# A change to a kernel

A Trainium2 kernel in raw Bass. Each change is traced through the code before it is run; then its result is given, and at the end why.

## The inputs

From the reference program:

~~~python
D_MODEL = 1024
BATCH = 1
SEQ = 1024
DEPTH = 2
DEC_BATCH = 1
DEC_SEQ = 64
PAST_LEN = 1024
CHUNK = 64
D_MIX = D_MODEL
A_WIDTH = D_MIX // 2
A_BLOCKS = 8
A_BLOCK_W = A_WIDTH // A_BLOCKS
CONV_W = 4
LRU_C = 8.0
B_HEAD_DIM = 64
B_WIDTH = D_MIX // 4
B_HEADS = B_WIDTH // B_HEAD_DIM
IDX_HEADS = 8
IDX_DIM = 32
TOPK_MAX = 256
C_HALF = 32
C_HEAD_DIM = 2 * C_HALF
C_WIDTH = D_MIX // 4
C_HEADS = C_WIDTH // C_HEAD_DIM
Q_BLOCK = 128
EPS = 1e-6
IN_SIZES = (A_WIDTH, A_WIDTH, B_WIDTH, B_WIDTH, B_WIDTH, B_WIDTH, IDX_HEADS * IDX_DIM, IDX_DIM, IDX_HEADS,
            C_WIDTH, C_WIDTH, C_WIDTH, C_WIDTH)
D_IN = sum(IN_SIZES)
kernel_name = 'hybrid_rglru_dsa_diffattn_stream_step'
~~~

The reference program's inputs, by name, type and shape:

~~~text
x_prompt: float32 [1, 1024, 1024]
x_sample: float32 [1, 64, 1024]
cache_a_conv: float32 [2, 1, 3, 512]
state_a_h: float32 [2, 1, 512]
cache_b_k: float32 [2, 1, 1024, 4, 64]
cache_b_v: float32 [2, 1, 1024, 4, 64]
cache_b_kidx: float32 [2, 1, 1024, 32]
cache_c_k: float32 [2, 1, 1024, 4, 64]
cache_c_v: float32 [2, 1, 1024, 4, 64]
norm_pre: float32 [2, 1024]
norm_post: float32 [2, 1024]
w_in: float32 [2, 1024, 3368]
w_out: float32 [2, 1024, 1024]
a_conv_w: float32 [2, 4, 512]
a_conv_b: float32 [2, 512]
a_rg_w: float32 [2, 8, 64, 64]
a_rg_b: float32 [2, 512]
a_in_w: float32 [2, 8, 64, 64]
a_in_b: float32 [2, 512]
a_lambda: float32 [2, 512]
c_lam_q1: float32 [2, 32]
c_lam_k1: float32 [2, 32]
c_lam_q2: float32 [2, 32]
c_lam_k2: float32 [2, 32]
c_subln: float32 [2, 64]
~~~

## The kernel

This version passes the check below. Parts that the changes do not touch are left out, as marked.

~~~python
import concourse.bass as bass
from concourse import mybir
from contextlib import ExitStack
DEPTH = 2
P = 128
DM = 1024
KT = DM // P
NPR, NSA = 1024, 64
N = NPR + NSA
NT = 9
SAMPLE = NT - 1
PAST = 1024
AW = 512
AJ = AW // P
TAPS = 4
AXW = (TAPS - 1) + NPR + (TAPS - 1) + NSA
ACW = AXW - (TAPS - 1)
AS0 = NPR + TAPS - 1
HB, DB = 4, 64
HC, DC = 4, 64
CHALF = 32
HI, DI = 8, 32
TOPK = 256
EPS = 1e-6
LRU_C = 8.0
BW = 256
UW = 256
BANK = 512
LOWEST = -3.4028234663852886e38
MASKED = -1e30
UNITS = ["iq", "ik", "ax0", "ax1", "ag0", "ag1", "ck", "cq", "bk", "bq", "bv", "bg", "cv", "cg"]
RING = 2
C_CONVW, C_CONVB, C_RB, C_IB, C_LAM, C_BUF, C_H0 = 0, 16, 20, 24, 28, 32, 44
C_GPRE, C_INIT, C_LAMV, C_SUB = 48, 56, 58, 58 + 4 * CHALF
C_N = C_SUB + DC
def rows(t):
    return P if t < SAMPLE else NSA
def width(t):
# ... lines 39 to 50 stand in the diff
def schedule():
    units = [(t, kind, h) for t in ORDER for kind in "CB" for h in range(4)]
    steps = []
    per = 8
    waiting = []
    def qk(i):
        return [("qk", i, m) for m in range(2 if units[i][1] == "C" else 1)]
    steps += qk(0)
    for i, (t, kind, h) in enumerate(units):
# ... lines 60 to 71 left out
        if i % per == 1 and i >= per:
            steps.append(("ytr", i // per - 1))
            waiting.append(i // per - 1)
        if i > per * (ORDER.index(SAMPLE) + 1) + 2 and i % per in (3, 5, 7) and waiting:
            steps.append(("proj", waiting.pop(0)))
    steps.append(("pv", len(units) - 1))
    steps.append(("ytr", NT - 1))
    for n in waiting + [NT - 1]:
# ... lines 80 to 87 stand in the diff
TMG = [(0, 4), (4, 8), (8, 9)]
# ... lines 89 to 95 stand in the diff
    return -(-(-(-width(ATT[i][0]) // P)) // 4)
def build(nc, x0, w_in, acst, gate_w, npost, w_out, ckT, kidxT, vcache,
          y, o_k, o_ik, o_v, o_conv, o_h):
    f32, bf16, i32, u16 = mybir.dt.float32, mybir.dt.bfloat16, mybir.dt.int32, mybir.dt.uint16
    ALU = mybir.AluOpType
    ACT = mybir.ActivationFunctionType
# ... lines 102 to 118 stand in the diff
        ident = sb("ident", P)
# ... lines 120 to 125 stand in the diff
        kTc = r_xn[:, 0:4 * PAST].rearrange("p (c n) -> p c n", c=4)
        vc = r_xn[:, 4 * PAST:8 * PAST].rearrange("p (k n) -> p k n", k=8)
        wo = r_xn[:, 0:KT * DM].rearrange("p (k n) -> p k n", k=KT)
        qk = r_qk[:, :].rearrange("p (c n) -> p c n", c=8)
        QK0 = {"ck": 0, "cq": 2, "bk": 4, "bq": 6}
        vg = r_vg[:, :].rearrange("p (t n) -> p t n", t=NT)
        VG0 = {"bv": 0, "bg": 1, "cv": 2, "cg": 3}
        xt = [r_vg[:, b * DM:(b + 1) * DM] for b in range(2)]
        xs = [r_vg[:, (2 + b) * DM:(3 + b) * DM] for b in range(2)]
        xsq = r_vg[:, 4 * DM:5 * DM]
        rl = [r_vg[:, b * N:(b + 1) * N] for b in range(2)]
        ac = [r_vg[:, j * ACW:(j + 1) * ACW] for j in range(AJ)]
        tw = [r_vg[:, (AJ + j) * ACW:(AJ + j + 1) * ACW] for j in range(AJ)]
        tall = r_vg[:, AJ * ACW:2 * AJ * ACW]
# ... lines 140 to 148 stand in the diff
        eqn = r_ix[:, :].bitcast(u16)[:, SCW + N:SCW + 2 * N]
        sc = {t: r_sc[:, SC0[t]:SC0[t] + width(t)] for t in SCORED}
        ex = [r_sc[:, b * N:(b + 1) * N] for b in range(4)]
        ring = [r_w[:, b * KT * UW:(b + 1) * KT * UW].rearrange("p (k n) -> p k n", k=KT) for b in range(RING)]
# ... lines 153 to 155 left out
        mixsq = r_w[:, :].bitcast(bf16)[:, 2 * (2 * NT * P + 1024 + DC):2 * (2 * NT * P + 1024 + DC) + DM]
        wg = r_res[:, :].rearrange("p (j g n) -> p j g n", j=AJ, g=2)
        res = r_res
        ssx, rsx = sm[:, 0:NT], sm[:, 16:16 + NT]
# ... lines 160 to 166 stand in the diff
        negm = sm[:, 152:156]
        den = sm[:, 156:160]
        rden = sm[:, 160:164]
        mixc = sm[:, 164:166]
# ... lines 171 to 179 left out
        ps = ctx.enter_context(nc.psum_tensor("ps", [P, 8 * BANK], f32))
# ... lines 181 to 184 left out
        def sem(name):
            s = ctx.enter_context(nc.semaphore(name))
            SEMS.append(s)
            return s
        filled = [sem("filled_a"), sem("filled_b")]
        drained = [sem("drained_a"), sem("drained_b")]
        t_filled, t_drained = sem("t_filled"), sem("t_drained")
        o_filled, o_drained = sem("o_filled"), sem("o_drained")
        x_in = [sem("x_in0"), sem("x_in1")]
        cst_in, wg_zero, wg_in = sem("cst_in"), sem("wg_zero"), sem("wg_in")
        w_ready = [sem("w_ready0"), sem("w_ready1")]
        ikc_in = sem("ikc_in")
        ss_ready, rs_ready, xs_ready = sem("ss_ready"), sem("rs_ready"), sem("xs_ready")
        rl_used = sem("rl_used")
        pads = sem("pads")
# ... lines 200 to 206 stand in the diff
        hl_ready = sem("hl_ready")
        sel_ready = sem("sel_ready")
        lam_s, lam_e, lam_ready = sem("lam_s"), sem("lam_e"), sem("lam_ready")
        negm_ready, comb_ready = sem("negm_ready"), sem("comb_ready")
        yh_ready, y_ready = sem("yh_ready"), sem("y_ready")
        yT_ready = sem("yT_ready")
        sso_ready, rso_ready, res_ready = sem("sso_ready"), sem("rso_ready"), sem("res_ready")
# ... lines 214 to 226 stand in the diff
                nc.gpsimd.memset(diagm[:, :], 0.0).then_inc(setup, 1)
                nc.gpsimd.memset(mhalf[:, :], -0.5)
                nc.gpsimd.memset(chunk[:, :], 0.0).then_inc(setup, 1)
# ... lines 230 to 236 stand in the diff
            return slot_ap[SLOT[key] % 2][0:r, 0:w]
        def wait_filled(eng, key):
            n = SLOT[key]
            eng.wait_ge(filled[n % 2], n // 2 + 1)
        def wait_drained(eng, key):
            n = SLOT[key]
            eng.wait_ge(drained[n % 2], n // 2 + 1)
        def drains(ins, key):
            return ins.then_inc(drained[SLOT[key] % 2], 1)
        def tokens_ready(eng):
            wait_drained(eng, ("tm", UNITS[-1], 1))
            wait_drained(eng, ("tm", UNITS[-1], 2))
# ... lines 249 to 253 left out
        def evac_pT(eng, copy, i, g):
# ... lines 255 to 259 left out
            k0, k1 = 4 * g, min(4 * g + 4, w // P)
            src = tbank.rearrange("p (c n) -> p c n", c=4)
# ... lines 262 to 267 left out
        def combine(dve, link, i, f):
            t, kind, h = ATT[i]
# ... lines 270 to 276 left out
            if kind == "B":
                vec.reciprocal(rr[0], d[0]).then_inc(comb_ready, 1)
# ... lines 279 to 284 left out
            vec.scalar_tensor_tensor(e0, e1, cf, e0, ALU.mult, ALU.add).then_inc(comb_ready, 1)
        def divide(dve, i, link):
            t, kind, h = ATT[i]
# ... lines 288 to 302 left out
        with nc.Fori(0, DEPTH) as layer:
            with nc.Block() as block:
                @block.sync
                def _(sp):
                    def load_x(t):
# ... lines 308 to 313 stand in the diff
                            wait_filled(sp, UNIT_END[UNITS[u - RING]])
                        sp.dma_start(ring[u % RING], w_in[layer, u]).then_inc(w_ready[u % RING], 16)
                    load_x(0)
                    load_x(1)
                    sp.dma_start(cst[:, :], acst[layer]).then_inc(cst_in, 16)
                    load_unit(0)
                    load_unit(1)
                    for g in range(4):
                        sp.dma_start(ikc[DI * g:DI * (g + 1), :], kidxT[layer]).then_inc(ikc_in, 16)
                    for t in range(2, NT):
                        load_x(t)
                    sp.wait_ge(wg_zero, 1)
                    for half in range(2):
                        hp = slice(64 * half, 64 * half + 64)
                        sp.dma_start(wg[hp, :, :, 64 * half:64 * half + 64], gate_w[layer, half])\
# ... lines 329 to 336 stand in the diff
                    sp.dma_start(kTc, ckT[layer]).then_inc(kc_in, 16)
                    sp.dma_start(vc, vcache[layer]).then_inc(kc_in, 16)
                    sp.wait_ge(cvl_done, 1)
                    sp.dma_start(o_conv[layer], sm[:, 192:216]).then_inc(stored, 16)
                    sp.wait_ge(hl_ready, 1)
                    sp.dma_start(o_h[layer], sm[:, 184:192]).then_inc(stored, 16)
                    wait_drained(sp, ("fm", "bk", 0))
                    wait_drained(sp, ("fm", "bk", 1))
                    sp.dma_start(o_k[layer, :, 0:2, :], qk[:, 4:6, :]).then_inc(stored, 16)
                    sp.dma_start(o_k[layer, :, 2:4, :], qk[:, 0:2, :]).then_inc(stored, 16)
                    tokens_ready(sp)
                    for n, c in enumerate((0, 2)):
                        sp.dma_start(o_v[layer, n, 0:NPR].rearrange("(t p) n -> p t n", p=P),
                                     vg[:, 0:SAMPLE, c * BW:(c + 1) * BW]).then_inc(stored, 16)
                        sp.dma_start(o_v[layer, n, NPR:N], vg[0:NSA, SAMPLE, c * BW:(c + 1) * BW]).then_inc(stored, 16)
                    last = max(i for i, (t, _, _) in enumerate(ATT) if t == SAMPLE)
                    def finish(n):
                        t = ORDER[n]
                        r, r0 = rows(t), P * t
                        if n >= 1:
                            sp.wait_ge(res_ready, n)
                        sp.dma_start(xres[0:r, :], y[r0:r0 + r, :]).then_inc(xres_in, 16)
                    def store(n):
                        t = ORDER[n]
                        r, r0 = rows(t), P * t
                        sp.wait_ge(res_ready, n + 1)
                        sp.dma_start(y[r0:r0 + r, :], res[0:r, :]).then_inc(y_stored, 16)
                    finish(0)
                    sp.wait_ge(o_filled, last + 1)
                    sp.dma_start(wo, w_out[layer]).then_inc(wo_in, 16)
# ... lines 367 to 370 left out
                    sp.wait_ge(y_stored, 16 * NT)
                    sp.wait_ge(stored, 16 * 8)
                    sp.wait_ge(ik_stored, 16)
                @block.gpsimd
                def _(pool):
                    steps = [0]
                    def link(ins):
                        steps[0] += 1
                        ins.then_inc(pool_step, 1)
                        pool.wait_ge(pool_step, steps[0])
                    nc.gpsimd.memset(r_res[:, :], 0.0).then_inc(wg_zero, 1)
# ... lines 382 to 391 left out
                    wait_drained(pool, ("fm", "ax1", 0))
                    wait_drained(pool, ("fm", "ax1", 1))
                    for j in range(AJ):
                        nc.gpsimd.tensor_copy(cvl[:, j, 0, :], ax[j][:, NPR:NPR + 3])
                        ins = nc.gpsimd.tensor_copy(cvl[:, j, 1, :], ax[j][:, AXW - 3:AXW])
                    ins.then_inc(cvl_done, 1)
# ... lines 398 to 403 stand in the diff
                        nc.gpsimd.tensor_tensor(ac[j], ac[j], tw[j], ALU.mult).then_inc(u_ready, 1)
                    for j in range(AJ):
                        pool.wait_ge(h_ready, 2 * j + 2)
                        if j == 0:
                            wait_drained(pool, ("fm", "ag1", 0))
                            wait_drained(pool, ("fm", "ag1", 1))
# ... lines 410 to 416 stand in the diff
                                continue
                            n, r = s[1] // 8, rows(t)
                            yy = yt[n % 2]
                            pool.wait_ge(o_drained, s[1] + 1)
# ... lines 421 to 451 left out
                def _(act):
# ... lines 453 to 461 left out
                    nc.scalar.activation(lams[:, 2:4], lams[:, 0:2], ACT.Exp).then_inc(lam_e, 1)
                    act.wait_ge(sp_e, 1)
                    nc.scalar.activation(spt[:, 1, :], spt[:, 0, :], ACT.Exp, scale=-1.0).then_inc(sp_e, 1)
                    def evac_fm(u, s):
# ... lines 466 to 476 stand in the diff
                            return
                        elif u[:2] == "ag":
                            j = 2 * int(u[2]) + s
                            ins = nc.scalar.activation(ag[:, j, :], src, ACT.Silu)
                        else:
# ... lines 482 to 510 stand in the diff
                    for j in range(AJ):
                        b = 2 * (j % 2)
                        for g, dst in enumerate((tw[b], tw[b + 1])):
                            key = ("ga", j, g)
                            if j >= 2:
                                act.wait_ge(decay_done if g == 0 else gx_done, j - 1)
                            wait_filled(act, key)
                            bias = cst[:, (C_RB, C_IB)[g] + j:(C_RB, C_IB)[g] + j + 1]
                            drains(nc.scalar.activation(dst, on_slot(key, ACW), ACT.Sigmoid, bias=bias), key)
# ... lines 520 to 525 stand in the diff
                            evac_fm(u, s)
                    act.wait_ge(m2_ready, AJ)
                    nc.scalar.activation(tall, tall, ACT.Sqrt, scale=-1.0).then_inc(root_ready, 1)
                    for u in UNITS[8:10]:
                        for s in range(2):
                            evac_fm(u, s)
                    for u in UNITS[10:]:
                        for g, (t0, t1) in enumerate(TMG):
# ... lines 534 to 540 left out
                            src = on_slot(key, (t1 - t0) * BW, r).rearrange("p (t n) -> p t n", n=BW)
                            fn = ACT.Silu if u[1] == "g" else ACT.Copy
                            drains(nc.scalar.activation(vg[0:r, t0:t1, c:c + BW], src, fn), key)
                    act.wait_ge(sel_ready, len(SCORED))
                    nmap = 0
                    for s in STEPS:
                        if s[0] == "qk":
# ... lines 548 to 557 left out
                            drains(ins, s)
# ... lines 559 to 562 left out
                        elif s[0] == "ytr":
# ... lines 564 to 567 left out
                            src = tbank.rearrange("p (c n) -> p c n", c=4)[:, :, 0:r]
# ... lines 569 to 580 left out
                def _(dve):
                    steps = [0]
                    def link(ins):
                        steps[0] += 1
                        ins.then_inc(dve_step, 1)
                        dve.wait_ge(dve_step, steps[0])
                    vec = nc.vector
                    dve.wait_ge(cst_in, 16)
                    for q in range(2):
# ... lines 590 to 592 left out
                        vec.tensor_reduce(lams[:, q:q + 1], lamjunk[:, :], X, ALU.add).then_inc(lam_s, 1)
# ... lines 594 to 605 left out
                    for t in range(NT):
# ... lines 607 to 609 left out
                        wait_filled(dve, ("xt", t))
                        src = on_slot(("xt", t), DM).rearrange("p (k n) -> p k n", k=KT)[:, :, 0:r]
                        g = cst[:, C_GPRE:C_GPRE + KT].unsqueeze(2).to_broadcast([P, KT, r])
                        drains(vec.tensor_tensor(xnT[:, :, P * t:P * t + r], src, g, ALU.mult), ("xt", t))
                    dve.wait_ge(lam_e, 1)
                    link(vec.tensor_tensor(lamp, lams[:, 3:4], lams[:, 2:3], ALU.subtract))
                    vec.tensor_tensor(nlam, lamp, cst[:, C_INIT:C_INIT + 1], ALU.subtract).then_inc(lam_ready, 1)
                    dve.wait_ge(sp_e, 2)
                    e, q, s2, acc = spt[:, 1, :], spt[:, 0, :], spt[:, 2, :], spt[:, 3, :]
                    link(vec.tensor_scalar(q, e, 2.0, None, ALU.add))
                    link(vec.reciprocal(q, q))
                    link(vec.tensor_tensor(q, q, e, ALU.mult))
                    link(vec.tensor_tensor(s2, q, q, ALU.mult))
                    link(vec.tensor_scalar(acc, s2, 1.0 / 17, None, ALU.mult))
                    for k in (15, 13, 11, 9, 7, 5, 3):
                        link(vec.scalar_tensor_tensor(acc, acc, 1.0 / k, s2, ALU.add, ALU.mult))
# ... lines 626 to 632 stand in the diff
                    ins.then_inc(pads, 1)
                    vec.memset(cnt, 0.0)
                    vec.memset(den, 1.0)
                    wait_drained(dve, ("iw",))
                    n = 0
                    for t in SCORED:
                        r, w = rows(t), width(t)
                        for h in range(HI):
                            wait_drained(dve, ("ix", t, h))
                            src = rl[n % 2][0:r, 0:w]
# ... lines 643 to 660 left out
                    dve.wait_ge(ik_stored, 16)
# ... lines 662 to 667 left out
                    def search(rounds):
                        base = steps[0]
                        per = 4
                        with dve.Fori(0, rounds) as i:
                            vec.scalar_tensor_tensor(cb, v, bitv, smask, ALU.bitwise_or, ALU.bitwise_xor)\
                               .then_inc(dve_step, 1)
                            dve.wait_ge(dve_step, i * per + (base + 1))
                            count(cb.bitcast(f32), None).then_inc(dve_step, 1)
                            dve.wait_ge(dve_step, i * per + (base + 2))
                            vec.tensor_scalar(kb, cnt, float(TOPK), bitf, ALU.is_ge, ALU.mult).then_inc(dve_step, 1)
                            dve.wait_ge(dve_step, i * per + (base + 3))
# ... lines 679 to 681 left out
                            dve.wait_ge(dve_step, i * per + (base + 4))
# ... lines 683 to 685 left out
                    for j in range(AJ):
                        wait_drained(dve, ("fm", "ax%d" % (j // 2), j % 2))
                        wcol = [cst[:, C_CONVW + AJ * k + j:C_CONVW + AJ * k + j + 1] for k in range(TAPS)]
                        link(vec.tensor_scalar(ac[j], ax[j][:, 0:ACW], wcol[0], cst[:, C_CONVB + j:C_CONVB + j + 1],
                                               ALU.mult, ALU.add))
                        for k in range(1, TAPS):
                            ins = vec.scalar_tensor_tensor(ac[j], ax[j][:, k:k + ACW], wcol[k], ac[j], ALU.mult, ALU.add)
                            if k < TAPS - 1:
# ... lines 694 to 708 stand in the diff
                        q = ax[j][:, 0:ACW]
                        vec.scalar_tensor_tensor(tw[j], q, -2.0, q, ALU.add, ALU.mult).then_inc(m2_ready, 1)
                    for j in range(AJ):
                        q = ax[j][:, 0:ACW]
                        ins = vec.tensor_scalar(q, q, -1.0, 1.0, ALU.mult, ALU.add)
                    link(ins)
                    for j in range(AJ):
# ... lines 716 to 719 left out
                        vec.tensor_tensor_scan(tw[j][:, AS0:ACW], a[:, AS0:ACW], ac[j][:, AS0:ACW],
                                               cst[:, C_H0 + j:C_H0 + j + 1], ALU.mult, ALU.add).then_inc(h_ready, 1)
# ... lines 722 to 749 left out
                    for s in STEPS:
                        if s[0] == "qk":
                            i, m = s[1], s[2]
                            t, kind, h = ATT[i]
# ... lines 754 to 784 left out
                def _(pe):
                    def wait_free(key):
                        n = SLOT[key]
                        if n >= 2:
                            pe.wait_ge(drained[n % 2], n // 2)
                    def fills(ins, key):
                        ins.then_inc(filled[SLOT[key] % 2], 1)
# ... lines 792 to 800 left out
                    def unit_in(u):
                        n = UNITS.index(u)
                        pe.wait_ge(w_ready[n % RING], 16 * (n // RING + 1))
                        return ring[n % RING]
                    def channels(u, s):
# ... lines 806 to 812 left out
                        fills(ins, key)
                    wait_drained(pe, ("xt", NT - 2))
                    wait_drained(pe, ("xt", NT - 1))
                    channels("iq", 0)
# ... lines 817 to 848 stand in the diff
                    pe.wait_ge(wg_in, 32)
                    for j in range(AJ):
                        pe.wait_ge(conv_done, j + 1)
                        for g in range(2):
# ... lines 853 to 875 left out
                    for s in STEPS:
                        if s[0] == "qk":
                            i, m = s[1], s[2]
                            t, kind, h = ATT[i]
                            r, w = rows(t), width(t)
                            if t == SAMPLE and not seen_sample:
                                pe.wait_ge(kc_in, 32)
# ... lines 883 to 893 stand in the diff
                                pe.wait_ge(sel_ready, SCORED.index(t) + 1)
                            parts = pieces(w)
                            if t < SAMPLE and masked is None:
# ... lines 897 to 910 stand in the diff
                                                           start=False, stop=True)
                                elif diag:
                                    ins = nc.tensor.matmul(out, diagm[:, :], chunk[:, :], start=False, stop=True)
                            fills(ins, s)
                        elif s[0] == "tr":
# ... lines 916 to 923 left out
                            for k in range(4 * g, min(4 * g + 4, -(-w // P))):
                                kn = min(P, w - P * k)
# ... lines 926 to 928 left out
                        elif s[0] == "pv":
                            i = s[1]
                            t, kind, h = ATT[i]
# ... lines 932 to 936 left out
                            for k in range(nk):
                                if t < SAMPLE:
                                    c = {"B": 0, "C": 2}[kind] * BW + DB * h
                                    vals, kn = vg[:, k, c:c + DB], P
                                else:
                                    vals, kn = sample_v(k, kind, h)
# ... lines 943 to 973 left out
def kernel(x_prompt, x_sample, cache_a_conv, state_a_h, cache_b_k, cache_b_v, cache_b_kidx, cache_c_k, cache_c_v,
# ... lines 975 to 983 left out
    at = 0
# ... lines 985 to 989 left out
    def cols(name):
# ... lines 991 to 1036 left out
    y, o_k, o_ik, o_v, o_conv, o_h = (np.asarray(r[n]) for n in outs)
# ... lines 1038 to 1041 left out
    o_ik = o_ik.transpose(0, 2, 1)
# ... lines 1043 to 1048 left out
~~~

## The check

Each version is built for the chip and then run in the instruction-level simulator with its race detector on. The run must end, and the outputs must be finite and agree with the reference within bounds. A version can fail by a data race, a semaphore race, a deadlock, NaN or inf, wrong values, a read of memory that it has not written, or a refusal by the build. The simulator fills memory that was never written with NaN and refuses most reads of bytes that still belong to an earlier tile. The race detector takes semaphore waits and drains, with what follows from them, as order. Queue order serves between TensorE's matmuls and transposes, except in the row-tile case below; on another engine it does not order a compute instruction's write after an earlier compute instruction's read, whatever the distance. It also counts as data races, when nothing orders them, two engines on one PSUM bank and 32-partition quadrant, reads included; two matmuls from different row tiles of one tiling mode into one bank and quadrant; and two Pool instructions in which different Q7 cores both read or both write the same 16 partitions, the cores being counted from each operand's start partition. A wait on an engine's compute instruction covers its earlier compute instructions. Most reads of SBUF or PSUM bytes last written under another tensor's name are refused, padding included.

## Change 1, to the kernel above

~~~diff
--- before.py
+++ after.py
@@ -39,12 +39,18 @@
     return P * (t + 1) if t < SAMPLE else PAST + NSA
 def pieces(w):
     return [(c, min(BANK, w - c)) for c in range(0, w, BANK)]
+def even_pieces(w):
+    n = -(-w // BANK)
+    assert w % (2 * n) == 0 or w == PAST + NSA
+    return [(c, BANK * i, min(-(-w // n) + -(-w // n) % 2, w - c)) for i, c in
+            enumerate(range(0, w, -(-w // n) + -(-w // n) % 2))]
 SCORED = [t for t in range(NT) if width(t) > TOPK]
 SC0, _at = {}, 0
 for _t in SCORED:
     SC0[_t] = _at
     _at += width(_t)
 SCW = _at
+IXW = SCW // 2 + N
 ORDER = [0, 1, 2, SAMPLE, 3, 4, 5, 6, 7]
 BITS = 31
 SPLITS = [8, 8, BITS - 16]
@@ -80,8 +86,13 @@
         steps.append(("proj", n))
     return units, steps
 ATT, STEPS = schedule()
-SLOTJOBS = [("xt", t) for t in range(NT)] + [("fm", "iq", 0), ("fm", "iq", 1), ("fm", "ik", 0), ("iw",)]
-SLOTJOBS += [("ix", t, h) for t in SCORED for h in range(HI)]
+SLOTJOBS = [("xt", t) for t in range(NT)] + [("fm", "iq", 0), ("fm", "iq", 1), ("fm", "ik", 0), ("iwt",), ("iw",)]
+for _t in SCORED:
+    SLOTJOBS += [("iqs", _t)] if _t == SCORED[0] else []
+    for _h in range(HI):
+        SLOTJOBS.append(("ix", _t, _h))
+        if _h == 3 and _t != SCORED[-1]:
+            SLOTJOBS.append(("iqs", SCORED[SCORED.index(_t) + 1]))
 SLOTJOBS += [("fm", u, s) for u in UNITS[2:6] for s in range(2)]
 SLOTJOBS += [("ga", j, g) for j in range(AJ) for g in range(2)]
 SLOTJOBS += [("fm", u, s) for u in UNITS[6:10] for s in range(2)]
@@ -89,7 +100,7 @@
 SLOTJOBS += [("tm", u, g) for u in UNITS[10:] for g in range(len(TMG))]
 SLOTJOBS += [s for s in STEPS if s[0] in ("qk", "proj")]
 SLOT = {k: n for n, k in enumerate(SLOTJOBS)}
-UNIT_END = {u: ("fm", u, 1) for u in UNITS[:10]} | {u: ("tm", u, 2) for u in UNITS[10:]} | {"ik": ("iw",)}
+UNIT_END = {u: ("fm", u, 1) for u in UNITS[:10]} | {u: ("tm", u, 2) for u in UNITS[10:]} | {"ik": ("iwt",)}
 MAPS = [s for s in STEPS if s[0] == "qk"]
 TJOB = {k: n for n, k in enumerate([s for s in STEPS if s[0] in ("tr", "ytr")])}
 def groups_of(i):
@@ -102,17 +113,27 @@
     X = mybir.AxisListType.X
     ctx = ExitStack()
     with ctx:
+        f32r = mybir.dt.float32r
+        room = [nc.sbuf_base]
+        def region(name, cols):
+            at = (room[0] + 31) // 32 * 32
+            room[0] = at + 4 * cols
+            return nc.alloc_sbuf_tensor_at(name, [P, cols], f32, offset=at), at
+        def rounded(name, cols, at):
+            return nc.alloc_sbuf_tensor_at(name, [P, cols], f32r, offset=at)
         def sb(name, cols, dt=f32):
-            return ctx.enter_context(nc.sbuf_tensor(name, [P, cols], dt))
-        r_xn = sb("r_xn", KT * N)
-        r_qk = sb("r_qk", 8 * N)
-        r_vg = sb("r_vg", NT * DM)
-        r_ax = sb("r_ax", AJ * AXW)
-        r_ag = sb("r_ag", AJ * N)
-        r_ix = sb("r_ix", 4288)
-        r_sc = sb("r_sc", SCW)
-        r_w = sb("r_w", RING * KT * UW)
-        r_res = sb("r_res", DM)
+            at = (room[0] + 31) // 32 * 32
+            room[0] = at + cols * (2 if dt == bf16 else 4)
+            return nc.alloc_sbuf_tensor_at(name, [P, cols], dt, offset=at)
+        r_xn, at_xn = region("r_xn", KT * N)
+        r_qk, at_qk = region("r_qk", 8 * N)
+        r_vg, at_vg = region("r_vg", NT * DM)
+        r_ax, at_ax = region("r_ax", AJ * AXW)
+        r_ag, at_ag = region("r_ag", AJ * N)
+        r_ix, at_ix = region("r_ix", IXW)
+        r_sc, at_sc = region("r_sc", SCW)
+        r_w, at_w = region("r_w", RING * KT * UW)
+        r_res, at_res = region("r_res", DM)
         gpost = sb("gpost", DM)
         xres = sb("xres", DM)
         cst = sb("cst", C_N)
@@ -120,6 +141,9 @@
         diagm = sb("diagm", P, bf16)
         chunk = sb("chunk", P, bf16)
         mhalf = sb("mhalf", HC)
+        selh = rounded("selh", P, (room[0] + 31) // 32 * 32)
+        sell = rounded("sell", P, (room[0] + 31) // 32 * 32 + 4 * P)
+        room[0] = (room[0] + 31) // 32 * 32 + 8 * P
         sm = sb("sm", 256)
         smi = sb("smi", 32, i32)
         xnT = r_xn[:, :].rearrange("p (k n) -> p k n", k=KT)
@@ -140,9 +164,17 @@
         ax = [r_ax[:, j * AXW:(j + 1) * AXW] for j in range(AJ)]
         yTb = r_ax[:, 0:4 * N].rearrange("p (c n) -> p c n", c=4)
         ag = r_ag[:, :].rearrange("p (j n) -> p j n", j=AJ)
-        iqT = r_ix[:, 0:2 * N].rearrange("p (c n) -> p c n", c=2)
-        ikT = r_ix[:, 2 * N:3 * N]
-        ikc = r_ix[:, 3 * N:3 * N + PAST]
+        iks = rounded("iks", N, at_ix)
+        ikcs = rounded("ikcs", PAST, at_ix + 4 * N)
+        ikf = r_ix[:, N + PAST:2 * N + PAST]
+        ikc = r_sc[:, SCW - PAST:SCW]
+        iwT = r_sc[0:HI, SCW - PAST - N:SCW - PAST]
+        iqs = [rounded("iqs%d" % b, HI * P, at_vg + 4 * (2 * N + b * HI * P)) for b in range(2)]
+        iqp = [rounded("iq_" + b, 2 * N, at_vg + 4 * (2 * N + 2 * HI * P + n * 2 * N)) for n, b in enumerate(("hi", "lo"))]
+        iq3 = [a[:, :].rearrange("p (c n) -> p c n", c=2) for a in iqp]
+        iqs4 = [a[:, :].rearrange("p (g c n) -> p g c n", g=4, c=2) for a in iqs]
+        qpc = r_ix[:, SCW // 2:SCW // 2 + 8 * P].rearrange("p (h m c n) -> p h m c n", h=2, m=2, c=2)
+        qpb = r_sc[:, 4 * N:4 * N + 4 * P].rearrange("p (h c n) -> p h c n", h=2, c=2)
         ixh = r_ix[:, :].bitcast(bf16)
         unsel = {t: ixh[:, SC0[t]:SC0[t] + width(t)] for t in SCORED}
         eqs = ixh[:, SCW:SCW + N]
@@ -160,7 +192,7 @@
         iw = sm[:, 32:32 + NT * HI].rearrange("p (t h) -> p t h", t=NT)
         cnt, need = sm[:, 104:111], sm[:, 112:119]
         bitf = sm[:, 120:121]
-        sp4 = sm[:, 124:128]
+        sp4, nsp8 = sm[:, 124:128], sm[:, 220:224]
         spt = sm[:, 128:144].rearrange("p (a j) -> p a j", a=4)
         lams = sm[:, 144:148]
         nlam = sm[:, 148:149]
@@ -200,7 +232,9 @@
         conv_done, cvl_done = sem("conv_done"), sem("cvl_done")
         sp_e, sp_ready = sem("sp_e"), sem("sp_ready")
         dve_step, pool_step = sem("dve_step"), sem("pool_step")
-        tanh_ready = sem("tanh_ready")
+        tanh_ready, ez_ready, ez1_ready = sem("tanh_ready"), sem("ez_ready"), sem("ez1_ready")
+        ikf_ready, high_ready, kc_high, kc_low = sem("ikf_ready"), sem("high_ready"), sem("kc_high"), sem("kc_low")
+        qc_ready, qb_ready, qp_zero = sem("qc_ready"), sem("qb_ready"), sem("qp_zero")
         decay_done, gx_done = sem("decay_done"), sem("gx_done")
         m2_ready, root_ready = sem("m2_ready"), sem("root_ready")
         u_ready, h_ready, ya_ready = sem("u_ready"), sem("h_ready"), sem("ya_ready")
@@ -214,13 +248,31 @@
         xres_in = sem("xres_in")
         kc_in, wo_in, gpost_in = sem("kc_in"), sem("wo_in"), sem("gpost_in")
         stored, y_stored, ik_stored = sem("stored"), sem("y_stored"), sem("ik_stored")
-        setup, copied = ctx.enter_context(nc.semaphore("setup")), ctx.enter_context(nc.semaphore("copied"))
+        setup = ctx.enter_context(nc.semaphore("setup"))
+        copied = [ctx.enter_context(nc.semaphore("copied%d" % t)) for t in range(NT)]
         with nc.Block() as block:
             @block.sync
             def _(sp):
-                sp.dma_start(y.rearrange("(a b) n -> a (b n)", a=64), x0.rearrange("(a b) n -> a (b n)", a=64))\
-                  .then_inc(copied, 16)
-                sp.wait_ge(copied, 16)
+                for t in range(NT):
+                    sp.dma_start(y[P * t:P * t + rows(t), :], x0[P * t:P * t + rows(t), :]).then_inc(copied[t], 16)
+            @block.vector
+            def _(dve):
+                dve.wait_ge(setup, 4)
+                idr = r_xn[:, 0:P]
+                nc.vector.tensor_copy(idr, ident[:, :]).then_inc(setup, 1)
+                dve.wait_ge(setup, 5)
+                fold = r_xn[:, P:P + DI]
+                nc.vector.tensor_tensor(fold, idr[:, 0:DI], idr[:, DI:2 * DI], ALU.add).then_inc(setup, 1)
+                dve.wait_ge(setup, 6)
+                nc.vector.tensor_tensor(fold, fold, idr[:, 2 * DI:3 * DI], ALU.add).then_inc(setup, 1)
+                dve.wait_ge(setup, 7)
+                nc.vector.tensor_tensor(fold, fold, idr[:, 3 * DI:4 * DI], ALU.add).then_inc(setup, 1)
+                dve.wait_ge(setup, 8)
+                for n, m in enumerate((selh, sell)):
+                    nc.vector.memset(m[:, :].bitcast(f32), 0.0).then_inc(setup, 1)
+                    dve.wait_ge(setup, 9 + 3 * n)
+                    for g in (n, n + 2):
+                        nc.vector.tensor_copy(m[:, DI * g:DI * (g + 1)], fold).then_inc(setup, 1)
             @block.gpsimd
             def _(pool):
                 nc.gpsimd.memset(ident[:, :], 0.0).then_inc(setup, 1)
@@ -230,7 +282,7 @@
                 pool.wait_ge(setup, 3)
                 nc.gpsimd.memset(chunk[0:64, 64:128], 1.0)
                 nc.gpsimd.affine_select(out=ident[:, :], in_=ident[:, :], compare_op=ALU.not_equal, fill=1.0,
-                                        base=0, pattern=[[-1, P]], channel_multiplier=1)
+                                        base=0, pattern=[[-1, P]], channel_multiplier=1).then_inc(setup, 1)
                 nc.gpsimd.affine_select(out=diagm[:, :], in_=diagm[:, :], compare_op=ALU.not_equal, fill=MASKED,
                                         base=0, pattern=[[-1, P]], channel_multiplier=1)
         def on_slot(key, w=3 * BANK, r=P):
@@ -308,6 +360,7 @@
                         r0 = P * t
                         if t >= 2:
                             sp.wait_ge(xs_ready, t - 1)
+                        sp.wait_ge(copied[t], 16)
                         sp.dma_start(xt[t % 2][0:rows(t), :], y[r0:r0 + rows(t), :]).then_inc(x_in[t % 2], 16)
                     def load_unit(u):
                         if u >= RING:
@@ -329,8 +382,8 @@
                           .then_inc(wg_in, 16)
                     sp.dma_start(gpost[:, :], npost[layer]).then_inc(gpost_in, 16)
                     load_unit(2)
-                    wait_drained(sp, ("fm", "ik", 0))
-                    sp.dma_start(o_ik[layer], ikT[0:DI, :]).then_inc(ik_stored, 16)
+                    sp.wait_ge(ikf_ready, 1)
+                    sp.dma_start(o_ik[layer], ikf[0:DI, :]).then_inc(ik_stored, 16)
                     for u in range(3, len(UNITS)):
                         load_unit(u)
                     wait_filled(sp, UNIT_END[UNITS[-1]])
@@ -398,6 +451,11 @@
                     for j in range(AJ):
                         wait_drained(pool, ("ga", j, 1))
                         nc.gpsimd.tensor_tensor(ac[j], ac[j], tw[2 * (j % 2) + 1], ALU.mult).then_inc(gx_done, 1)
+                        q = ax[j][:, 0:ACW]
+                        pool.wait_ge(tanh_ready, j + 1)
+                        nc.gpsimd.tensor_scalar(q, q, 1.0, None, ALU.add).then_inc(ez1_ready, 1)
+                        pool.wait_ge(ez1_ready, j + 1)
+                        nc.gpsimd.tensor_tensor(q, q, tw[2 * (j % 2)], ALU.mult).then_inc(decay_done, 1)
                     pool.wait_ge(gx_done, AJ)
                     pool.wait_ge(root_ready, 1)
                     for j in range(AJ):
@@ -410,7 +468,38 @@
                         nc.gpsimd.tensor_tensor(ag[:, j, 0:NPR], ag[:, j, 0:NPR], tw[j][:, 0:NPR], ALU.mult)
                         nc.gpsimd.tensor_tensor(ag[:, j, NPR:N], ag[:, j, NPR:N], tw[j][:, AS0:ACW],
                                                 ALU.mult).then_inc(ya_ready, 1)
+                    pool.wait_ge(sel_ready, len(SCORED))
+                    nc.gpsimd.memset(qpc, 0.0)
+                    nc.gpsimd.memset(qpb, 0.0).then_inc(qp_zero, 1)
+                    pool.wait_ge(qp_zero, 1)
+                    for key in (("fm", "cq", 0), ("fm", "cq", 1), ("fm", "bq", 0), ("fm", "bq", 1)):
+                        wait_drained(pool, key)
+                    def pad_c(n):
+                        t, r = ORDER[n], rows(ORDER[n])
+                        if n:
+                            wait_filled(pool, ("qk", 8 * n - 5, 1))
+                        for g in range(4):
+                            rg = slice(CHALF * g, CHALF * (g + 1))
+                            ins = nc.gpsimd.tensor_copy(qpc[rg, g // 2, g % 2, :, 0:r],
+                                                        qk[rg, QK0["cq"]:QK0["cq"] + 2, P * t:P * t + r])
+                        ins.then_inc(qc_ready, 1)
+                    def pad_b(n):
+                        t, r = ORDER[n], rows(ORDER[n])
+                        if n:
+                            wait_filled(pool, ("qk", 8 * n - 1, 0))
+                        for g in range(2):
+                            rg = slice(DB * g, DB * (g + 1))
+                            ins = nc.gpsimd.tensor_copy(qpb[rg, g, :, 0:r],
+                                                        qk[rg, QK0["bq"]:QK0["bq"] + 2, P * t:P * t + r])
+                        ins.then_inc(qb_ready, 1)
+                    pad_c(0)
+                    pad_b(0)
                     for s in STEPS:
+                        if s[0] == "qk" and s[2] == 0:
+                            if s[1] % 8 == 4 and s[1] // 8 + 1 < NT:
+                                pad_c(s[1] // 8 + 1)
+                            if s[1] % 8 == 0 and s[1]:
+                                pad_b(s[1] // 8)
                         if s[0] == "pv":
                             t, kind, h = ATT[s[1]]
                             if h < 3:
@@ -466,11 +555,13 @@
                         key = ("fm", u, s)
                         wait_filled(act, key)
                         src = on_slot(key, N)
-                        if u == "iq":
-                            ins = nc.scalar.activation(iqT[:, s, :], src, ACT.Copy)
-                        elif u == "ik":
-                            ins = nc.scalar.activation(ikT, src, ACT.Copy)
-                        elif u[:2] == "ax":
+                        if u in ("iq", "ik"):
+                            if u == "ik":
+                                nc.scalar.activation(ikf[0:DI, :], src[0:DI, :], ACT.Copy).then_inc(ikf_ready, 1)
+                            nc.scalar.activation(iks[:, :] if u == "ik" else iq3[0][:, s, :], src, ACT.Copy)\
+                              .then_inc(high_ready, 1)
+                            return
+                        if u[:2] == "ax":
                             j = 2 * int(u[2]) + s
                             nc.scalar.activation(ax[j][:, 3:3 + NPR], src[:, 0:NPR], ACT.Copy)
                             drains(nc.scalar.activation(ax[j][:, AXW - NSA:AXW], src[:, NPR:N], ACT.Copy), key)
@@ -482,29 +573,49 @@
                             scale = {"cq": CHALF ** -0.5, "bq": DB ** -0.5}.get(u, 1.0)
                             ins = nc.scalar.activation(qk[:, QK0[u] + s, :], src, ACT.Copy, scale=scale)
                         drains(ins, key)
+                    wait_drained(act, ("xt", NT - 2))
+                    wait_drained(act, ("xt", NT - 1))
                     evac_fm("iq", 0)
                     evac_fm("iq", 1)
                     evac_fm("ik", 0)
+                    wait_filled(act, ("iwt",))
+                    drains(nc.scalar.activation(iwT, on_slot(("iwt",), N, HI), ACT.Copy), ("iwt",))
                     wait_filled(act, ("iw",))
                     nc.scalar.activation(sm[:, 32:32 + SAMPLE * HI], on_slot(("iw",), SAMPLE * HI), ACT.Copy)
                     drains(nc.scalar.activation(sm[0:NSA, 32 + SAMPLE * HI:32 + NT * HI],
                                                 on_slot(("iw",), NT * HI)[0:NSA, SAMPLE * HI:NT * HI], ACT.Copy),
                            ("iw",))
                     n = 0
+                    def stack_out(t):
+                        key = ("iqs", t)
+                        r = rows(t)
+                        wait_filled(act, key)
+                        src = on_slot(key, 8 * r).rearrange("p (g c n) -> p g c n", g=4, c=2)
+                        drains(nc.scalar.activation(iqs4[t % 2][:, :, :, 0:r], src, ACT.Copy), key)
                     for t in SCORED:
+                        if t == SCORED[0]:
+                            stack_out(t)
                         for h in range(HI):
                             key = ("ix", t, h)
                             wait_filled(act, key)
                             if n >= 2:
                                 act.wait_ge(rl_used, n - 1)
-                            if n == 0:
-                                wait_drained(act, ("xt", NT - 2))
-                                wait_drained(act, ("xt", NT - 1))
-                            ins = nc.scalar.activation(rl[n % 2][0:rows(t), 0:width(t)],
-                                                       on_slot(key, width(t), rows(t)), ACT.Relu,
-                                                       scale=(DI ** -0.5) * (HI ** -0.5))
+                            r, w = rows(t), width(t)
+                            pcs = even_pieces(w)
+                            cn = pcs[0][2]
+                            same = sum(1 for z in pcs if z[2] == cn)
+                            src = on_slot(key, 3 * BANK, r).rearrange("p (b n) -> p b n", b=3)[:, 0:same, 0:cn]
+                            dst = rl[n % 2][0:r, 0:same * cn].rearrange("p (b n) -> p b n", b=same)
+                            scale = (DI ** -0.5) * (HI ** -0.5)
+                            ins = nc.scalar.activation(dst, src, ACT.Relu, scale=scale)
+                            if same < len(pcs):
+                                c0, b0, cn = pcs[-1]
+                                ins = nc.scalar.activation(rl[n % 2][0:r, c0:w], on_slot(key, b0 + cn, r)[:, b0:],
+                                                           ACT.Relu, scale=scale)
                             drains(ins, key)
                             n += 1
+                            if h == 3 and t != SCORED[-1]:
+                                stack_out(SCORED[SCORED.index(t) + 1])
                     for u in UNITS[2:6]:
                         for s in range(2):
                             evac_fm(u, s)
@@ -520,6 +631,11 @@
                         if j == 0:
                             act.wait_ge(sp_ready, 1)
                         wait_drained(act, ("ga", j, 0))
+                        if j == 0:
+                            act.wait_ge(cvl_done, 1)
+                        act.wait_ge(conv_done, j + 1)
+                        nc.scalar.activation(ax[j][:, 0:ACW], tw[b], ACT.Exp, scale=nsp8[:, j:j + 1]).then_inc(ez_ready, 1)
+                        act.wait_ge(ez_ready, j + 1)
                         nc.scalar.activation(tw[b], tw[b], ACT.Tanh, scale=sp4[:, j:j + 1]).then_inc(tanh_ready, 1)
                     for u in UNITS[6:8]:
                         for s in range(2):
@@ -626,7 +742,23 @@
                     link(vec.scalar_tensor_tensor(acc, acc, 1.0, q, ALU.add, ALU.mult))
                     link(vec.tensor_scalar(s2, lam, -1.0, 0.0, ALU.mult, ALU.max))
                     link(vec.scalar_tensor_tensor(acc, acc, 2.0, s2, ALU.mult, ALU.add))
+                    vec.tensor_scalar(nsp8, acc, -LRU_C, None, ALU.mult)
                     vec.tensor_scalar(sp4, acc, LRU_C / 2, None, ALU.mult).then_inc(sp_ready, 1)
+                    half = slice(64, P)
+                    dve.wait_ge(ikc_in, 64)
+                    vec.tensor_copy(ikcs[:, :], ikc).then_inc(kc_high, 1)
+                    dve.wait_ge(kc_high, 1)
+                    vec.tensor_tensor(ikcs[half, :], ikc[half, :], ikcs[half, :].bitcast(f32), ALU.subtract)\
+                       .then_inc(kc_low, 1)
+                    for n, (u, c) in enumerate((("iq", 0), ("iq", 1), ("ik", 0))):
+                        key = ("fm", u, c)
+                        dve.wait_ge(high_ready, n + 1)
+                        src = on_slot(key, N)
+                        if u == "iq":
+                            ins = vec.tensor_tensor(iq3[1][:, c, :], src, iq3[0][:, c, :].bitcast(f32), ALU.subtract)
+                        else:
+                            ins = vec.tensor_tensor(iks[half, :], src[half, :], iks[half, :].bitcast(f32), ALU.subtract)
+                        drains(ins, key)
                     for j in range(AJ):
                         vec.memset(ax[j][:, 0:3], 0.0)
                         ins = vec.tensor_copy(ax[j][:, 3 + NPR:6 + NPR], cst[:, C_BUF + 3 * j:C_BUF + 3 * j + 3])
@@ -694,15 +826,6 @@
                                 link(ins)
                         ins.then_inc(conv_done, 1)
                     search(SPLITS[1])
-                    dve.wait_ge(cvl_done, 1)
-                    dve.wait_ge(conv_done, AJ)
-                    for j in range(AJ):
-                        tau = tw[2 * (j % 2)]
-                        q = ax[j][:, 0:ACW]
-                        dve.wait_ge(tanh_ready, j + 1)
-                        link(vec.tensor_scalar(q, tau, 1.0, None, ALU.add))
-                        link(vec.reciprocal(q, q))
-                        vec.scalar_tensor_tensor(q, tau, 2.0, q, ALU.mult, ALU.mult).then_inc(decay_done, 1)
                     dve.wait_ge(decay_done, AJ)
                     dve.wait_ge(gx_done, AJ)
                     for j in range(AJ):
@@ -817,32 +940,57 @@
                     channels("iq", 1)
                     channels("ik", 0)
                     w = unit_in("ik")
+                    wait_free(("iwt",))
+                    for c0, cn in pieces(N):
+                        for k in range(KT):
+                            ins = nc.tensor.matmul(on_slot(("iwt",))[0:HI, c0:c0 + cn], w[:, k, P:P + HI],
+                                                   xnT[:, k, c0:c0 + cn], start=(k == 0), stop=(k == KT - 1))
+                    fills(ins, ("iwt",))
                     wait_free(("iw",))
+                    wait_drained(pe, ("iwt",))
                     for t in range(NT):
-                        for k in range(KT):
-                            ins = nc.tensor.matmul(on_slot(("iw",))[0:rows(t), HI * t:HI * (t + 1)],
-                                                   xnT[:, k, P * t:P * t + rows(t)], w[:, k, P:P + HI],
-                                                   start=(k == 0), stop=(k == KT - 1))
+                        ins = nc.tensor.transpose(on_slot(("iw",))[0:rows(t), HI * t:HI * (t + 1)],
+                                                  iwT[:, P * t:P * t + rows(t)], ident[0:HI, 0:HI])
                     fills(ins, ("iw",))
+                    def stack(t):
+                        key = ("iqs", t)
+                        r = rows(t)
+                        wait_free(key)
+                        for g in range(4):
+                            rg = slice(DI * g, DI * (g + 1))
+                            for n, m in enumerate((selh, sell)):
+                                ins = nc.tensor.matmul(on_slot(key)[:, 2 * r * g:2 * r * (g + 1)], m[rg, :],
+                                                       iq3[n][rg, :, P * t:P * t + r], start=(n == 0), stop=(n == 1))
+                        fills(ins, key)
+                    pe.wait_ge(setup, 14)
                     for key in (("fm", "iq", 0), ("fm", "iq", 1), ("fm", "ik", 0)):
                         wait_drained(pe, key)
-                    pe.wait_ge(ikc_in, 64)
+                    pe.wait_ge(kc_low, 1)
                     for t in SCORED:
                         r, w = rows(t), width(t)
+                        if t == SCORED[0]:
+                            stack(t)
+                        wait_drained(pe, ("iqs", t))
                         for h in range(HI):
                             key = ("ix", t, h)
                             wait_free(key)
-                            g = slice(DI * (h % 4), DI * (h % 4) + DI)
-                            for c0, cn in pieces(w):
-                                if t < SAMPLE:
-                                    keys = ikT[g, c0:c0 + cn]
-                                elif c0 < PAST:
-                                    keys = ikc[g, c0:c0 + cn]
-                                else:
-                                    keys = ikT[g, NPR:N]
-                                ins = nc.tensor.matmul(on_slot(key)[0:r, c0:c0 + cn],
-                                                       iqT[g, h // 4, P * t:P * t + r], keys, start=True, stop=True)
+                            q = iqs4[t % 2][:, h % 4, h // 4, :]
+                            for c0, b0, cn in even_pieces(w):
+                                parts = [(c0, cn)]
+                                if t == SAMPLE and c0 < PAST < c0 + cn:
+                                    parts = [(c0, PAST - c0), (PAST, c0 + cn - PAST)]
+                                for k0, kn in parts:
+                                    if t < SAMPLE:
+                                        keys = iks[:, k0:k0 + kn]
+                                    elif k0 < PAST:
+                                        keys = ikcs[:, k0:k0 + kn]
+                                    else:
+                                        keys = iks[:, NPR + k0 - PAST:NPR + k0 - PAST + kn]
+                                    o = b0 + k0 - c0
+                                    ins = nc.tensor.matmul(on_slot(key)[:, o:o + kn], q, keys, start=True, stop=True)
                             fills(ins, key)
+                            if h == 3 and t != SCORED[-1]:
+                                stack(SCORED[SCORED.index(t) + 1])
                     for u in UNITS[2:6]:
                         channels(u, 0)
                         channels(u, 1)
@@ -883,11 +1031,11 @@
                                 seen_sample = True
                             wait_free(s)
                             if kind == "C":
-                                p0, pn = DC * (h % 2) + CHALF * m, CHALF
-                                q, kk = QK0["cq"] + h // 2, QK0["ck"] + h // 2
+                                q, kk = qpc[:, h % 2, m, h // 2, 0:r], QK0["ck"] + h // 2
                             else:
-                                p0, pn = DB * (h % 2), DB
-                                q, kk = QK0["bq"] + h // 2, QK0["bk"] + h // 2
+                                q, kk = qpb[:, h % 2, h // 2, 0:r], QK0["bk"] + h // 2
+                            if h == 0 and m == 0:
+                                pe.wait_ge(qc_ready if kind == "C" else qb_ready, i // 8 + 1)
                             cc = (2 if kind == "C" else 0) + h // 2
                             masked = unsel.get(t) if kind == "B" else None
                             if masked is not None:
@@ -897,14 +1045,14 @@
                                 parts = pieces(w - P) + [(w - P, P)]
                             for c0, cn in parts:
                                 if t < SAMPLE:
-                                    keys = qk[p0:p0 + pn, kk, c0:c0 + cn]
+                                    keys = qk[:, kk, c0:c0 + cn]
                                 elif c0 < PAST:
-                                    keys = kTc[p0:p0 + pn, cc, c0:c0 + cn]
+                                    keys = kTc[:, cc, c0:c0 + cn]
                                 else:
-                                    keys = qk[p0:p0 + pn, kk, NPR:N]
+                                    keys = qk[:, kk, NPR:N]
                                 out = on_slot(s)[0:r, c0:c0 + cn]
                                 diag = t < SAMPLE and c0 + cn == w and masked is None
-                                ins = nc.tensor.matmul(out, qk[p0:p0 + pn, q, P * t:P * t + r], keys,
+                                ins = nc.tensor.matmul(out, q, keys,
                                                        start=True, stop=not (diag or masked is not None))
                                 if masked is not None:
                                     ins = nc.tensor.matmul(out, diagm[:, 0:r], masked[:, c0:c0 + cn],
~~~

### Trace

1. The hunks in order.
- `even_pieces`: score pieces, one per bank. `IXW = SCW // 2 + N`.
- `SLOTJOBS`: new jobs `("iwt",)` and `("iqs", t)`; `UNIT_END["ik"]` becomes `("iwt",)`.
- Allocation by hand; float32r tensors `selh`, `sell`; float32r aliases `iks`, `ikcs`, `iqs`, `iqp`; views `ikf`, `ikc`, `iwT`, `qpc`, `qpb`; `nsp8`.
- New semaphores; `copied[t]` per tile; a setup block on VectorE builds `selh` and `sell`.
- SP: `o_ik` is stored from `ikf`.
- Pool: decay arithmetic, `pad_c`, `pad_b`.
- ScalarE: hi copies, `stack_out`, banked Relu, an Exp before Tanh.
- VectorE: lo parts; the decay block is removed.
- TensorE: `iwt`, transposes, `stack`, full-height score and qk matmuls.

2. Sizes. Widths for t = 2..8 are 384, 512, 640, 768, 896, 1024, 1088, so SCW = 5312 and IXW = 2656 + 1088 = 3744. `ikf` ends at 2·1088 + 1024 = 3200 and `qpc` covers 2656..3680, both inside. `iqp[1]` ends at 2176 + 2048 + 4352 = 8576, under 9216. `r_ix` shrinks by 544 columns and the selectors add 256, so space falls.

3. `setup` counts. Pool gives three printed increments, counting the memset of `ident`, `diagm` and `chunk`, and the `ident` select makes 4. VectorE makes 5, 6, 7, 8. The memset makes 9, the wait is 9, and two copies make 11. The second memset makes 12, the wait is 9 + 3 = 12, and the copies make 14, which is `pe.wait_ge(setup, 14)`. The counts agree.

4. The `diagm` select follows the `ident` select on Pool with no increment. The `chunk` memset precedes both. These three are unchanged apart from the increment, and they write different tensors.

5. Slots. `xt` is 0..8, iq0 9, iq1 10, ik 11, iwt 12, iw 13, `("iqs", 2)` 14, `("ix", 2, 0)` 15. Jobs 9, 10 and 11 are now drained by VectorE after `dve.wait_ge(high_ready, n + 1)`. That wait covers both ScalarE reads of the slot, so the two engines do not meet on a bank. `wait_free(("iwt",))` needs `drained[0] >= 6`, from jobs 0..10 even. It is met after the iq1 subtraction.

6. Aliases on `r_vg`. `iqp[0]` spans columns 4224..6400 and overlaps `xsq` (4096..5120). The new ScalarE waits on `("xt", 7)` and `("xt", 8)` precede the write. `iq3[0]` and `iq3[1]` are written and read under their own names. `ac` and `tw` later rewrite these bytes under `r_vg`, after the `("fm", "ax…")` drains that follow the last score matmul.

7. `stack(t)`: is the PSUM use legal? The lines are
`rg = slice(DI * g, DI * (g + 1))` and
`nc.tensor.matmul(on_slot(key)[:, 2 * r * g:2 * r * (g + 1)], m[rg, :], iq3[n][rg, :, P * t:P * t + r], ...)`.
Both operands start at partition 32g with K = 32. The Trainium skill, "TensorE: Matmul & The Clock Gate", states that the row tile follows the start partition of the operands. It also states that matmuls in distinct row groups run concurrently. So g = 0..3 are four row tiles of one tiling mode.

8. Output columns for t = 2, r = 128: g = 0 writes 0..256, g = 1 writes 256..512, g = 2 writes 512..768, g = 3 writes 768..1024. All are on 128 partitions. The definition of `slot_ap` is left out. The Relu view `b=3` over `3 * BANK` treats a slot as three whole banks of 512 columns. Then g = 0 and g = 1 share the slot's first bank, and g = 2 and g = 3 share the second, in every quadrant.

9. What orders g = 0 against g = 1? The loop holds no wait. The only increment is `fills(ins, key)` on the last matmul. The Trainium skill, "PSUM — Partial Sum Buffer", states that different row tiles may not access one bank at the same time and that software must separate them. The check excludes queue order across row tiles. The g = 1, n = 0 matmul therefore conflicts with the g = 0 matmuls in the same bank. This happens on every schedule, at the first `stack(2)` of layer 0. For t = 8, r = 64, all four row tiles land in columns 0..512 of one bank.

10. Could the old code have had this pattern? It used one row tile of any one tiling mode per slot job, with a `wait_free` between jobs, so the conflict is new with this change.

11. Earlier build or read faults. `q = iqs4[t % 2][:, h % 4, h // 4, :]` reads all 128 columns. For t = 8 `stack_out` writes only `0:r`, but `iqs0` columns 64..128 hold t = 6 data under the same name, so the read is of written bytes. The `selh` memset goes through `.bitcast(f32)` on the same tensor. `vec.tensor_tensor(iks[half, :], src[half, :], ...)` has one PSUM input. The `ikcs` subtraction has both SBUF inputs starting at partition 64. The Trainium skill does not say what rule governs writers or shapes of float32r operands, so a refusal there stays open.

12. `even_pieces`. For w = 384 there is one piece. For w = 640 there are two of 320 at banks 0 and 1. For w = 1088, n = 3 gives 363 + 1 = 364, so the pieces are 364, 364, 360. The last splits at 1024 into 296 and 64, at offsets 1024 and 1320, inside bank 2. Each matmul has `start=True` on its own columns and nothing accumulates.

13. `ikc` and `iwT` sit at `r_sc` columns 4288..5312 and 3200..4288. `sc[8]` starts at 4224 and is written late by VectorE, after its own `ikc` reads were awaited through `kc_low`. The transposes that read `iwT` are covered by `wait_drained(dve, ("iw",))`.

14. Decay on Pool. Exp writes `ax[j]` after `cvl_done` and `conv_done`. Tanh overwrites `tw[b]` after `ez_ready`. With τ = tanh(z/2), where z = 8·sp·r, 2τ/(1+τ) equals 1 − e^(−z). The new value (1 + e^(−z))·τ equals the same quantity. On waits, j = 2 needs `decay_done >= 1`, which needs only `tanh_ready >= 1`, so no cycle forms.

15. Padding. `pad_c(1)` waits for `("qk", 3, 1)`, the last C map of tile 0, and `pad_b(1)` waits for `("qk", 7, 0)`. Both close the overwrite against TensorE. The `pad_c` copies start at partitions 0, 32, 64, 96 on disjoint ranges, after the `qp_zero` wait. Across calls, `pad_c(0)` reads `qk` partitions 32..64 counted from start 32, while the following `pad_b(0)` reads 0..64 counted from 0, with no wait between them. That may count as a Pool core conflict, which is again a data race and comes later. `qpc` also overlaps `eqs` and `eqn`, and `sel_ready` precedes the memset.

16. Weighing. The row-tile conflict in `stack` follows from printed lines and is certain on every schedule once the kernel builds. It comes at slot 14 of layer 0, before the possible Pool conflict of step 15. A build refusal over float32r would come earlier, but no printed line or stated rule forces it. The forecast is a data race, a PSUM bank conflict between row tiles in `stack(2)`.

Verdict before the run: it fails with a data race (chance of passing: 6 in 100).

### Result

The version failed with a data race.

~~~text
PsumBankConflict: PSUM bank conflict (core 0): PE WRITE(ps) and the earlier PE WRITE(ps) both use PSUM bank 0, partitions 0-31, and nothing orders them: the earlier instruction is PE instruction #179 and engine PE is only synchronized with PE instructions through #168. PSUM collision: two Tensor Engine matmuls from different row tiles (stationary operands at SBUF partitions 0 and 32, tiling mode 32x128) write the same PSUM bank quadrant (partitions 0-127 and 0-127) without ordering. The PE array runs different row tiles of one tiling mode concurrently; on trn2 this is NRT error 1004 (PSUM_COLLISION) at 4 or more fp32 columns per matmul and silently wrong sums at 1-2 columns.
Prior Instruction I-3487 :  PE Matmult out=[dt.float32@ps_set:[[4096, 128], [1, 256]]] in=[dt.float32r@iq_lo_74_set+256:[[2176, 32], [1088, 2], [1, 128]], dt.float32r@sell_66_set:[[128, 32], [1, 128]]] start_tensor_calc=False stop_tensor_calc=True tile_size=(32, 128) tile_position=(0, 0) 
Current Instruction I-3488 :  PE Matmult out=[dt.float32@ps_set+256:[[4096, 128], [1, 256]]] in=[dt.float32r@iq_hi_73_set+69888:[[2176, 32], [1088, 2], [1, 128]], dt.float32r@selh_65_set+4096:[[128, 32], [1, 128]]] start_tensor_calc=True stop_tensor_calc=False tile_size=(32, 128) tile_position=(32, 0) 
~~~

## Trying a fix

Steps 7 to 9 found it: PE #179 (I-3488, `selh`, partition 32) follows I-3487 (`sell`, partition 0) into bank 0, synchronized only through #168. Each row tile must await the previous one. Step 15's Pool copies slip likewise, across Q7 cores, and need fences before and after.

~~~diff
--- before.py
+++ after.py
@@ -236,4 +236,5 @@
         ikf_ready, high_ready, kc_high, kc_low = sem("ikf_ready"), sem("high_ready"), sem("kc_high"), sem("kc_low")
         qc_ready, qb_ready, qp_zero = sem("qc_ready"), sem("qb_ready"), sem("qp_zero")
+        stack_step = sem("stack_step")
         decay_done, gx_done = sem("decay_done"), sem("gx_done")
         m2_ready, root_ready = sem("m2_ready"), sem("root_ready")
@@ -483,5 +484,8 @@
                             ins = nc.gpsimd.tensor_copy(qpc[rg, g // 2, g % 2, :, 0:r],
                                                         qk[rg, QK0["cq"]:QK0["cq"] + 2, P * t:P * t + r])
+                            if g == 0:
+                                link(ins)
                         ins.then_inc(qc_ready, 1)
+                        pool.wait_ge(qc_ready, n + 1)
                     def pad_b(n):
                         t, r = ORDER[n], rows(ORDER[n])
@@ -492,5 +496,8 @@
                             ins = nc.gpsimd.tensor_copy(qpb[rg, g, :, 0:r],
                                                         qk[rg, QK0["bq"]:QK0["bq"] + 2, P * t:P * t + r])
+                            if g == 0:
+                                link(ins)
                         ins.then_inc(qb_ready, 1)
+                        pool.wait_ge(qb_ready, n + 1)
                     pad_c(0)
                     pad_b(0)
@@ -959,7 +966,11 @@
                         for g in range(4):
                             rg = slice(DI * g, DI * (g + 1))
+                            if g:
+                                pe.wait_ge(stack_step, 3 * SCORED.index(t) + g)
                             for n, m in enumerate((selh, sell)):
                                 ins = nc.tensor.matmul(on_slot(key)[:, 2 * r * g:2 * r * (g + 1)], m[rg, :],
                                                        iq3[n][rg, :, P * t:P * t + r], start=(n == 0), stop=(n == 1))
+                            if g < 3:
+                                ins.then_inc(stack_step, 1)
                         fills(ins, key)
                     pe.wait_ge(setup, 14)
~~~

Each row tile in `stack` now starts after the previous tile's second matmul, three counts per scored tile, so no two share a bank unordered. In the pads, the g = 0 copy uses the ordinary cores; its `link` closes earlier Pool work, and the final wait closes the shifted copies. The risk is in left-out Pool lines that use `pool_step` otherwise, and in a later fault that the early stop hid. A pass is more likely than not. Chance of passing: 66 in 100.

The patched version passed the check.

The pass confirms the `stack_step` waits; it was not run on a chip. They cure the fault and give up overlap between row groups. At r = 128 the wait before g = 2 exceeds the need, since that row tile opens another bank; at r = 64 it is needed. No run tested the Pool fences alone. The cause's "PE #179 (I-3488" is wrong: #179 is the earlier instruction, I-3487.

## Why change 1 failed

The check and the Trainium skill, "PSUM — Partial Sum Buffer", give the rule: different row tiles of one tiling mode must not write one bank and quadrant unless software orders them. That page reports an error for wide outputs and silently wrong sums for narrow ones, so the kernel would be at fault on a chip too. Before the change, `wait_free` between one-row-tile score jobs kept the order.

The trace in hindsight. Steps 7 to 9 decided it. Step 8 leaned on the left-out `slot_ap`; the message confirms the shared bank. Step 15 is right that the `pad_c` copies of one call take disjoint ranges: in the patched version g = 1, 2 and 3 stand unlinked and pass. Its cross-call conflict was never shown by a run; the patched version closes it with the waits on `qc_ready` and `qb_ready`. The float32r doubt of step 11 is settled: the kernel built.

To carry over. Where a loop slices matmul operands at different 32-partition starts, compute the PSUM bank and the 32-partition quadrants of each output: two row tiles of one tiling mode need separate banks, separate quadrants, or an order such as a semaphore wait between them, since TensorE queue order does not separate them.
